# A change to a kernel

A Trainium2 kernel in raw Bass. Each change is traced through the code before it is run; then its result is given, and at the end why.

## The inputs

From the reference program:

~~~python
D_MODEL = 1024
BATCH = 1
SEQ = 256
DEPTH = 2
N_EVEN = (DEPTH + 1) // 2
N_ODD = DEPTH // 2
DN_ALPHA = (2.0 * DEPTH) ** 0.25
DN_BETA = (8.0 * DEPTH) ** -0.25
LN_EPS = 1e-5
NEG = -1e30
Q_BLOCK = 128
GM_WIDTH = D_MODEL // 2
GM_GROUPS = 4
GM_GROUP_DIM = GM_WIDTH // GM_GROUPS
GM_CHUNK = 128
MLA_HEADS = 8
MLA_NOPE = 64
MLA_ROPE = 32
MLA_V = 64
MLA_Q_RANK = D_MODEL // 4
MLA_KV_RANK = D_MODEL // 8
ROPE_BASE = 10000.0
AB_IN = 2 * GM_WIDTH + MLA_Q_RANK + MLA_KV_RANK + MLA_ROPE
AB_MIX = GM_WIDTH + MLA_HEADS * MLA_V
AB_SPLITS = (GM_WIDTH, 2 * GM_WIDTH, 2 * GM_WIDTH + MLA_Q_RANK,
             2 * GM_WIDTH + MLA_Q_RANK + MLA_KV_RANK)
NSA_HEADS = 16
NSA_GROUPS = 2
NSA_HPG = NSA_HEADS // NSA_GROUPS
NSA_DH = 64
NSA_CMP_LEN = 32
NSA_CMP_STRIDE = 16
NSA_CMP_HIDDEN = 256
NSA_SEL_LEN = 64
NSA_TOPK = 8
NSA_SEL_QBLOCK = 64
NSA_WINDOW = 512
NSA_BRANCHES = 3
NSA_KV = NSA_GROUPS * NSA_DH
C_MIX = NSA_HEADS * NSA_DH
NSA_FORCE = 1e4
MOE_GROUPS = 4
TOP_K = 2
def setup_inputs(seed=0):
    out = dict(first_inputs(seed))
    for name, value in second_inputs(seed + 1).items():
        if name != "x":
            out[name + "_2"] = value
    return out
def setup_inputs(seed=0):
    import zlib
    import numpy as np
    out = dict(_drawn_inputs(seed))
    spreads = {}
    factors = {'ab_gm_ln_b': 3.218,
     'ab_mla_q_norm': 4.335,
     'c_gate_b': 2.726,
     'mlstm_b_i_2': 45.608,
     'mlstm_norm_w_2': 3.019,
     'norm_xattn_w_2': 8.0,
     'norm_mem_w_2': 3.113,
     'norm_final_w_2': 8.411}
    for name, (base, spread) in spreads.items():
        noise = np.random.default_rng([zlib.crc32(name.encode()), seed]).standard_normal(out[name].shape)
        drawn = base * np.exp(spread * noise) if base else spread * noise
        out[name] = __import__('jax').numpy.asarray(drawn.astype(out[name].dtype))
    for name, factor in factors.items():
        out[name] = (out[name] * factor).astype(out[name].dtype)
    return out
~~~

## The kernel

This version passes the check below. Parts that the changes do not touch are left out, as marked.

~~~python
import math
from contextlib import ExitStack
import numpy as np
import concourse.bass as bass
from concourse import mybir
F32 = mybir.dt.float32
F32R = mybir.dt.float32r
I32 = mybir.dt.int32
U32 = mybir.dt.uint32
ALU = mybir.AluOpType
ACT = mybir.ActivationFunctionType
AX_X = mybir.AxisListType.X
P = 128
TOK = 256
TT = TOK // P
D = 1024
# ... lines 17 to 25 left out
class Signal:
    def __init__(self, sem):
        self.sem, self.count, self.base = sem, 0, 0
    def up(self, n=1):
        self.count += n
        return self.sem, n
# ... lines 32 to 34 left out
    def now(self):
        return self.sem, self.count
# ... lines 37 to 94 left out
class Core:
# ... lines 96 to 112 left out
    def new_sem(self, name):
        return self.ctx.enter_context(self.nc.semaphore(name))
    def sig(self, name):
        if name not in self.signals:
            self.signals[name] = Signal(self.new_sem(name))
        return self.signals[name]
    def link(self, eng, ins):
# ... lines 120 to 122 left out
        eng.wait_ge(*s.now())
# ... lines 124 to 129 left out
    def join(self, pool=True):
# ... lines 131 to 134 left out
        def _(pe):
            pe.drain().then_inc(*s.up())
            pe.wait_ge(s.sem, total)
        @self.block.scalar
        def _(act):
            act.drain().then_inc(*s.up())
            act.wait_ge(s.sem, total)
        @self.block.vector
        def _(dve):
            dve.drain().then_inc(*s.up())
            dve.wait_ge(s.sem, total)
        if pool:
            @self.block.gpsimd
            def _(pool):
                pool.drain().then_inc(*s.up())
                pool.wait_ge(s.sem, total)
        for x in self.signals.values():
            x.base = x.count
def constants(c):
# ... lines 154 to 157 left out
    c.S, c.S_rounded = c.sb_twice("scores", [P, 2, 8, TOK])
# ... lines 159 to 166 left out
    c.gain, c.bias = c.sb("gain", [P, D]), c.sb("bias", [P, D])
    c.mask = c.sb("mask", [P, TOK])
    c.x = c.sb("x", [P, TT, D])
    c.xT, xl = c.sb_twice("xT", [P, KD, TOK])
# ... lines 171 to 189 left out
    def _(act):
        act.dma_start(c.x[:, :, :], c.arg["x"][0].rearrange("(t p) d -> p t d", p=P)).then_inc(*x_landed.up(16))
        act.wait_ge(*x_landed.now())
# ... lines 193 to 196 left out
    def _(pool):
        for dst, src in items:
            pool.dma_start(dst, src, allow_slow_non_contiguous=True).then_inc(*landed.up(16))
def load_params(c, items):
    landed = c.sig("params_landed")
    @c.block.scalar
    def _(act):
        for dst, src in items:
            act.dma_start(dst, src, allow_slow_non_contiguous=True).then_inc(*landed.up(16))
        act.wait_ge(*landed.now())
def bcast(v, n=P):
    return v.partition_broadcast(n)
def transpose_stage(c, groups, join=True, before=None):
# ... lines 210 to 214 left out
    def _(pe):
        for g, (ins, dst, who) in enumerate(groups):
            if before is not None:
                pe.wait_ge(*before(g))
            if g >= 8:
                w0 = groups[g - 8][2]
                pe.wait_ge(*copied[w0].at(sum(x[2] == w0 for x in groups[:g - 7])))
            for i, a in enumerate(ins):
                last = nc.tensor.transpose(c.psum[0:a.shape[1], g % 8, i * P:(i + 1) * P], a, c.ident[:, :])
            last.then_inc(*turned.up())
# ... lines 225 to 237 left out
    def _(act):
        copies(act, "act", lambda d, s: nc.scalar.activation(d, s, ACT.Copy))
    @c.block.vector
    def _(dve):
        copies(dve, "dve", nc.vector.tensor_copy)
    if join:
        c.join()
def split_copy(c, name, eng, dst, src, ready, high, done):
# ... lines 246 to 249 left out
    else:
        done_now = done.up()
        eng.wait_ge(high.sem, high.base + done.count - done.base)
        c.nc.vector.tensor_tensor(lo, src, hi.bitcast(F32), ALU.subtract).then_inc(*done_now)
def rows_to_columns(c, src, dst, n, join=True):
# ... lines 255 to 264 left out
def norm_stage(c, items, join=True, done=None):
# ... lines 266 to 287 left out
    def _(act):
        for j, it in enumerate(items):
            n = it["src"].shape[1]
            act.wait_ge(*have_stats.at(j + 1))
            nc.scalar.activation(c.rstd[:, j, 0:n, :], c.var[:, j, 0:n, :], ACT.Sqrt).then_inc(*have_rstd.up())
# ... lines 293 to 306 left out
                    last = nc.vector.scalar_tensor_tensor(dst, dst, r, it["bias"], ALU.mult, ALU.add)
# ... lines 308 to 324 left out
def rms_scales(c, j, src, gain, y, landed):
# ... lines 326 to 329 left out
    def _(act):
        if landed is not None:
            act.wait_ge(*landed)
        for t in range(TT):
            junk = c.psum[:, 4 * j + 2 * t:4 * j + 2 * t + 2, :].rearrange("p a b -> p (a b)")
            nc.scalar.activation(junk, src[:, t, :], ACT.Square, accum_out=c.stats[:, j, t, 0:1])
        act.drain().then_inc(*summed.up())
    @c.block.vector
    def _(dve):
        if landed is not None:
            dve.wait_ge(*landed)
        for t in range(TT):
            nc.vector.tensor_tensor(y[:, t, :], src[:, t, :], gain, ALU.mult)
        dve.wait_ge(*summed.now())
        nc.vector.tensor_scalar(var, ss, 1.0 / D, RMS_EPS, ALU.mult, ALU.add).then_inc(*rooted.up())
    @c.block.scalar
    def _(act):
        act.wait_ge(*rooted.now())
        nc.scalar.activation(r, var, ACT.Sqrt).then_inc(*rooted.up())
    @c.block.vector
    def _(dve):
        dve.wait_ge(*rooted.now())
        inverse_root(c, r, var, c.newton[:, 0:TT, :])
        for t in range(TT):
            nc.vector.tensor_scalar(c.diag[:, j, t, :], c.ident[:, :], c.rstd[:, j, t, :], None, ALU.mult)
        dve.drain().then_inc(*ready.up())
def rms_columns(c, parts, join=True):
# ... lines 357 to 361 left out
    def _(pe):
        for g, (j, y, dst, k0, t) in enumerate(groups):
            pe.wait_ge(*c.sig(f"rms_diagonal_{j}").now())
            for i in range(4):
                last = nc.tensor.matmul(c.psum[:, bank(g), i * P:(i + 1) * P], y[:, t, (k0 + i) * P:(k0 + i + 1) * P],
                                        c.diag[:, j, t, :], start=True, stop=True)
            last.then_inc(*turned.up())
# ... lines 369 to 378 left out
    def _(act):
        copies(act, 0, lambda d, s: nc.scalar.activation(d, s, ACT.Copy))
    @c.block.vector
    def _(dve):
        copies(dve, 1, nc.vector.tensor_copy)
# ... lines 384 to 387 left out
        self.xT, self.w, self.n0, self.width, self.who, self.take = xT, w, n0, width, who, take
# ... lines 389 to 443 left out
class Step:
    def __init__(self, who, run):
        self.who, self.run = who, run
def split(eng, name, tiles):
    for tile in tiles:
        if tile.s is not None and name not in tile.split_by:
# ... lines 450 to 458 left out
    def _(act):
        split(act, "act", tiles)
    @c.block.vector
    def _(dve):
        split(dve, "dve", tiles)
def projection(c, jobs, join=True, then=None):
# ... lines 465 to 469 left out
    def _(pe):
        for j, job in enumerate(jobs):
            if j >= 4:
                w0 = jobs[j - 4].who
                pe.wait_ge(*taken[w0].at(sum(x.who == w0 for x in jobs[:j - 3])))
            job.multiply(c, pe, j % 4)
# ... lines 476 to 488 left out
    def _(act):
        takes(act, "act")
    @c.block.vector
    def _(dve):
        takes(dve, "dve")
# ... lines 494 to 497 left out
def attention(c, batches, n, dv, q, k, v, out, scale, bias, paired=True, causal=True, gated=None, join=True, ahead=(), weight=None, then=None, between={}, third=None):
    nc = c.nc
    with ExitStack() as ctx:
        if third is None:
            third = c.sb("probs_third", [P, 512], ctx=ctx)[:, :]
    PT = [c.PT[:, 0, :], c.PT[:, 1, :], third]
    S = c.S[:, :, :, :].rearrange("p a (h b) t -> p (a h) b t", h=2)
# ... lines 505 to 593 left out
    def _(dve):
# ... lines 595 to 620 left out
        def prepare(u):
# ... lines 622 to 628 left out
            if gated is not None and nk == TOK:
# ... lines 630 to 633 left out
                dve.wait_ge(*scaled.now())
                dve.drain().then_inc(*probs.up(len(of_unit[u])))
            elif gated is not None:
                nc.vector.scalar_tensor_tensor(dst, sc, scale, gated[0](t, nk), ALU.mult, ALU.mult).then_inc(*scaled.up())
                dve.wait_ge(*scaled.now())
# ... lines 639 to 646 left out
            else:
                if bias is None:
                    nc.vector.tensor_scalar(dst, sc, scale, None, ALU.mult).then_inc(*scaled.up())
                else:
                    nc.vector.scalar_tensor_tensor(dst, sc, scale, bias(t, h, nk), ALU.mult, ALU.add).then_inc(*scaled.up())
                dve.wait_ge(*scaled.now())
# ... lines 653 to 666 left out
MLA_QK = MLA_NOPE + MLA_ROPE
MLA_QR, MLA_KVR = 256, 128
ROPE_BASE = 10000.0
def causal_bias(c):
    def bias(t, h, nk):
# ... lines 672 to 679 left out
def post_norm(c, columns=True):
# ... lines 681 to 683 left out
    def _(dve):
        dve.wait_ge(*landed)
    norm_stage(c, [dict(src=c.x[:, :, :], dst=c.x[:, :, :], kind="ln", eps=LN_EPS, gain=c.gain[:, :],
                        bias=c.bias[:, :])], join=False, done=done)
# ... lines 688 to 703 left out
def ab_mixer(c, cat, ctx, ahead):
# ... lines 705 to 744 left out
    def _(dve):
# ... lines 746 to 748 left out
        dve.wait_ge(*c.sig("mixer_params_landed").now())
# ... lines 750 to 766 left out
    def _(act):
        act.wait_ge(*angles.at(1))
        nc.scalar.activation(trig[:, :, :, :], ang[:, :, :, :], ACT.Sin)
    ws_turned, ws_masked = c.sig("spatial_turned"), c.sig("spatial_masked")
    @c.block.tensor
    def _(pe):
        ws = c.ring.take(pe, arg["ab_gm_ws"][0].rearrange("g t s -> t g s"))
        for g in range(GM_G):
            last = nc.tensor.transpose(c.psum[:, 0, g * P:(g + 1) * P], ws[:, g, :], c.ident[:, :])
        last.then_inc(c.ring.used, 1)
        c.ws_tile = c.ring.tiles
    @c.block.vector
    def _(dve):
        dve.wait_ge(c.ring.used, c.ws_tile)
        nc.vector.tensor_tensor(wsT[:, :, :], c.psum[:, 0, :].rearrange("p (g t) -> p g t", g=GM_G),
                                c.tri01[:, :].unsqueeze(1).broadcast_to([P, GM_G, P]), ALU.mult)
# ... lines 783 to 790 left out
    def _(pe):
        for t in range(TT):
            for g in range(GM_G):
                last = nc.tensor.matmul(c.psum[:, t, g * P:(g + 1) * P], wsT[:, g, :], v[:, t, g * P:(g + 1) * P],
                                        start=True, stop=True)
            last.then_inc(*mixed.up())
    @c.block.vector
    def _(dve):
        for t in range(TT):
            dve.wait_ge(*mixed.at(t + 1))
            for g in range(GM_G):
                s = slice(g * P, (g + 1) * P)
                nc.vector.scalar_tensor_tensor(cat[:, t, s], c.psum[:, t, s], bs[:, g:g + 1], u[:, t, s],
                                               ALU.add, ALU.mult)
# ... lines 805 to 818 left out
    def _(dve):
        nc.vector.memset(vrow[:, :, MLA_H * MLA_V:], 0.0)
        kr = low[:, :, MLA_QR + MLA_KVR:]
        for t in range(TT):
            cos, sin = (trig[:, i, t, :].unsqueeze(1).broadcast_to([P, MLA_H, half]) for i in (1, 0))
            q = qrow[:, t, :, MLA_NOPE:]
            rope(c, (q[:, :, 0:half], q[:, :, half:]), cos, sin,
                 [x[:, :].rearrange("p (h d) -> p h d", h=MLA_H) for x in tmp], None)
            rope(c, (kr[:, t, 0:half], kr[:, t, half:]), trig[:, 1, t, :], trig[:, 0, t, :], [x[:, 0:half] for x in tmp], None)
            dve.drain()
            nc.vector.tensor_copy(krow[:, t, :, MLA_NOPE:], kr[:, t, :].unsqueeze(1).broadcast_to([P, MLA_H, MLA_ROPE]))
# ... lines 830 to 833 left out
    attention(c, [(t, 0) for t in range(TT)], MLA_H, MLA_V, ahead=ahead(),
# ... lines 835 to 837 left out
              scale=MLA_QK ** -0.5, bias=causal_bias(c), paired=False)
NSA_H, NSA_G, NSA_D = 16, 2, 64
# ... lines 840 to 845 left out
def nsa_mixer(c, cat, ctx, ahead):
# ... lines 847 to 895 left out
    def input_low(dve):
        dve.wait_ge(*high.at(1))
        nc.vector.tensor_tensor(parts[1], c.xT[:, :, :], c.xh[:, :, :].bitcast(F32), ALU.subtract).then_inc(*c.sig("input_split").up())
    projection(c, [
        Step("act", lambda act: nc.scalar.activation(c.xh[:, :, :], c.xT[:, :, :], ACT.Copy).then_inc(*high.up())),
# ... lines 901 to 912 left out
    def _(dve):
        dve.wait_ge(*c.sig("mixer_params_landed").now())
# ... lines 915 to 929 left out
    def _(pe):
        pe.wait_ge(*c.sig("blocks_padded").now())
        pe.wait_ge(*c.sig("mixer_params_landed").now())
        pe.wait_ge(*built.at(2))
        for i, name in enumerate(("c_w_ck1", "c_w_cv1")):
            src = k_tiles(arg[name][0])
            for m in range(2):
                w1 = c.ring.take(pe, src[:, :, m * P:(m + 1) * P])
                for j in range(pair):
                    first = (i * pair + j) * at_j
                    last = nc.tensor.matmul(c.psum[:, 2 * i + m, 0:P], w1[:, j, :], block_rows[:, first:first + P],
# ... lines 941 to 956 left out
    def _(act):
        act.wait_ge(c.ring.used, c.cmp_tile)
        for i in range(2):
            last = nc.scalar.activation(hid[:, i], c.psum[:, 2 * i:2 * i + 2, 0:NSA_G * NCMP], ACT.Gelu_apprx_tanh)
        act.drain().then_inc(*squashed.up())
        act.wait_ge(*built.at(3))
        nc.scalar.activation(gates[:, :, :], gates[:, :, :], ACT.Sigmoid)
    @c.block.vector
    def _(dve):
        dve.wait_ge(*compressed.at(3))
        nc.vector.tensor_copy(kc[0:64, :], c.psum[0:64, 4, 0:NSA_G * NCMP])
        nc.vector.tensor_copy(kc[64:128, :], c.psum[64:128, 5, 0:NSA_G * NCMP])
        for g in range(NSA_G):
            nc.vector.tensor_copy(vc[:, g, :], c.psum[0:NCMP, 6 + g, 0:NSA_D])
# ... lines 971 to 975 left out
    def _(pe):
        for t in range(TT):
            for h in range(NSA_H):
                g, a = h // NSA_HPG, h % 2
                rows = slice(a * 64, a * 64 + 64)
                last = nc.tensor.matmul(c.psum[:, 2 * a + t, (h // 2) * NCMP:(h // 2 + 1) * NCMP],
                                        qT[rows, h // 2, t * P:(t + 1) * P], kc[rows, g * NCMP:(g + 1) * NCMP], start=True, stop=True)
        last.then_inc(*scored.up())
    @c.block.vector
    def _(dve):
        dve.wait_ge(*scored.at(1))
        for t in range(TT):
            for a in range(2):
                nc.vector.scalar_tensor_tensor(
                    sc[:, t, a:NSA_H:2, :], c.psum[:, 2 * a + t, 0:8 * NCMP].rearrange("p (h n) -> p h n", n=NCMP), NSA_D ** -0.5,
                    ends[:, t, :].unsqueeze(1).broadcast_to([P, 8, NCMP]), ALU.mult, ALU.add)
        dve.drain()
        c.dve(nc.vector.tensor_reduce(red[:, :, :], sc[:, :, :, :], AX_X, ALU.max))
        nc.vector.tensor_tensor(sc[:, :, :, :], sc[:, :, :, :], red[:, :, :].unsqueeze(3).broadcast_to([P, TT, NSA_H, NCMP]),
# ... lines 995 to 998 left out
        c.dve(nc.vector.tensor_tensor(sc[:, :, :, :], sc[:, :, :, :], red[:, :, :].unsqueeze(3).broadcast_to([P, TT, NSA_H, NCMP]), ALU.mult))
        nc.vector.tensor_tensor(sc[:, :, :, :], sc[:, :, :, :], ends01[:, :, :].unsqueeze(2).broadcast_to([P, TT, NSA_H, NCMP]),
                                ALU.mult).then_inc(*softened.up())
    @c.block.scalar
    def _(act):
        act.wait_ge(*in_exp.at(1))
        nc.scalar.activation(sc[:, :, :, :], sc[:, :, :, :], ACT.Exp).then_inc(*exped.up())
# ... lines 1006 to 1025 left out
    def _(dve):
        for j in range(4):
# ... lines 1028 to 1034 left out
            gt = gates[:, t, g * 8:g * 8 + 8].unsqueeze(2).broadcast_to([P, 8, NSA_D])
# ... lines 1036 to 1038 left out
    branches = ((2, vs, osel), (3, vwg, cat))
# ... lines 1040 to 1043 left out
    def add(dve, t, b, h, written):
# ... lines 1045 to 1047 left out
        dve.wait_ge(*written.now())
        c.dve(nc.vector.tensor_tensor(o, o, (oc, osel)[branch][:, t, at], ALU.add))
    attention(c, [(t, (branch, g)) for g in range(NSA_G) for branch in range(2) for t in (1, 0)], NSA_HPG, NSA_D,
# ... lines 1051 to 1054 left out
              scale=NSA_D ** -0.5, bias=causal_bias(c), ahead=ahead(), weight=gate, then=add)
# ... lines 1056 to 1066 left out
def stream_ffn(c, n, start, then, ctx):
# ... lines 1068 to 1160 left out
    def steps(eng, step):
        step(0, 0)
        if loops:
            with eng.Fori(0, loops) as i:
                for j in range(FIRST, FIRST + U):
                    step(j, i)
        for j in rest:
            step(j, 0)
    @c.block.scalar
    def _(act):
        def step(j, i):
# ... lines 1172 to 1180 left out
        steps(act, step)
        split(act, "act", then)
    @c.block.vector
    def _(dve):
        def step(j, i):
# ... lines 1186 to 1195 left out
        steps(dve, step)
        split(dve, "dve", then)
        add(dve, n - 1, 0)
    gate_squashed.count += n
    hidden_ready.count += n
    added.count += 2 * n
    c.join()
def logits_stage(c, wr, br, n, logits, again=None):
# ... lines 1204 to 1206 left out
    def _(pe):
        pe.wait_ge(*c.sig("router_params_landed").now())
        pe.wait_ge(*c.sig("router_padded").now())
        for t in range(TT):
            for k in range(KD):
                last = nc.tensor.matmul(c.psum[:, t, 0:P], c.xT[:, k, t * P:(t + 1) * P], wr[:, k, :],
                                        start=(k == 0), stop=(k == KD - 1))
        last.then_inc(*ready.up())
    @c.block.vector
    def _(dve):
        dve.wait_ge(*c.sig("router_params_landed").now())
        dve.wait_ge(*ready.at(1))
        if again is not None:
            m = again.shape[2]
            nc.vector.tensor_tensor(again, c.psum[:, 0:TT, 0:m], br[:, 0:m].unsqueeze(1).broadcast_to([P, TT, m]), ALU.add)
        c.dve(nc.vector.tensor_tensor(logits, c.psum[:, 0:TT, 0:n], br.unsqueeze(1).broadcast_to([P, TT, n]), ALU.add))
class SplitExpert:
    def __init__(self, c, p0, per, chunks, xg, squashed, hidden, outT, landed, used):
# ... lines 1225 to 1229 left out
        flat = c.xT[:, :, :].rearrange("p k t -> p (k t)")
# ... lines 1231 to 1236 left out
        self.rows = c.xT[:, :, :].rearrange("p k t -> p (k t)")[:, 1024:2048]
# ... lines 1238 to 1242 left out
        self.base = {x: x.count for x in self.halves + (self.window_low, self.windowed, self.rows_act, self.rows_dve, self.rows_turned)}
        self.base[c.sig("hidden_ready")], self.base[c.sig("gate_squashed")] = c.sig("hidden_ready").count + 1, c.sig("gate_squashed").count
    def count(self, n):
        for x in self.base:
            if x not in (self.c.sig("hidden_ready"), self.c.sig("gate_squashed")):
                x.count += n * (2 * self.chunks if x in self.halves else 1)
# ... lines 1249 to 1253 left out
    def up(self, j):
        return self.gate(j) + 1
# ... lines 1256 to 1261 left out
    def tensor(self, pe, i, wait_written, spare):
# ... lines 1263 to 1278 left out
        def third(j, between=None):
# ... lines 1280 to 1282 left out
            for h in range(2):
# ... lines 1284 to 1289 left out
                if between and h == 0:
                    between()
# ... lines 1292 to 1295 left out
        for j in range(chunks):
# ... lines 1297 to 1303 left out
            third(j, (lambda: turn(chunks - 1)) if j == chunks - 2 else None)
# ... lines 1305 to 1317 left out
        before = q - HIGHS if q >= HIGHS else q - HIGHS + 3 * self.chunks - self.per
# ... lines 1319 to 1461 left out
class SmallExperts:
    W = 64
    def __init__(self, c, p0, n, unroll, xg, outT, twice, tiles, landed, used, cnt, off):
# ... lines 1465 to 1471 left out
        flat = c.xT[:, :, :].rearrange("p k t -> p (k t)")
# ... lines 1473 to 1485 left out
        self.base = {x: x.count for x in self.each}
    def count(self):
        for x, each in self.each.items():
            x.count += each * self.n
# ... lines 1490 to 1497 left out
    def by_width(self, eng, x, i, small, wide):
        count = eng.value_load(self.cnt[0:1, bass.ds(x + self.unroll * i, 1)], min_val=0, max_val=TOK)
        with eng.If(count < self.W + 1):
# ... lines 1501 to 1534 left out
    def third(self, pe, x):
# ... lines 1536 to 1570 left out
    def tensor(self, pe):
        for x in range(-1, self.n):
# ... lines 1573 to 1578 left out
            if x >= 0:
                self.by_width(pe, x, 0, lambda: self.third(pe, x), lambda: self.wide_third(pe, x))
# ... lines 1581 to 1670 left out
    def steps(self, eng, step):
        turns = (self.n - 4) // self.unroll
        for x in range(-3, 1):
            step(eng, x, 0)
        with eng.Fori(0, turns) as i:
            for x in range(1, 1 + self.unroll):
                step(eng, x, i)
        for x in range(1 + turns * self.unroll, self.n):
            step(eng, x, 0)
# ... lines 1680 to 1698 left out
def split_rows(c, rows):
# ... lines 1700 to 1704 left out
    def _(act):
        nc.scalar.activation(high, rows, ACT.Copy).then_inc(*rounded.up())
    @c.block.vector
    def _(dve):
        dve.wait_ge(*rounded.now())
        nc.vector.tensor_tensor(low, rows, high.bitcast(F32), ALU.subtract).then_inc(*c.sig("rows_split").up())
    return high, low
def sparse_experts(c, n, chunks, unroll, narrow, rows, oh, pw, gate, up, down, outT, alpha, ctx, params=(), meanwhile=None):
# ... lines 1713 to 1745 left out
    def _(pool):
        c.pool(nc.gpsimd.iota(iota_i, pattern=[[1, SLOTS]], base=0, channel_multiplier=0))
        nc.gpsimd.tensor_copy(iota, iota_i).then_inc(*iotas.up())
        nc.gpsimd.memset(xg[:, :, SLOTS:], 0.0)
    @c.block.vector
    def _(dve):
# ... lines 1752 to 1765 left out
        c.dve(nc.vector.tensor_tensor(prod[:, :, :, :], oh[:, :, :, :], place[:, :, :].unsqueeze(2).broadcast_to([P, TT, 2, n]), ALU.mult))
# ... lines 1767 to 1782 left out
    def _(pe):
# ... lines 1784 to 1790 left out
        pe.wait_ge(*c.sig("rows_split").now())
# ... lines 1792 to 1797 left out
        for k in range(KD):
            if k == 6:
                pe.wait_ge(*spread_act.now())
                pe.wait_ge(*spread_dve.now())
# ... lines 1802 to 1807 left out
        pe.wait_ge(*copied.now())
# ... lines 1809 to 1814 left out
    def _(dve):
        dve.wait_ge(*spread_turned.now())
        nc.vector.tensor_copy(spread[:, 2:4, :].rearrange("p s t -> p (s t)"), c.psum[:, 7, :]).then_inc(spread_dve.sem, 1)
        for k in range(0, KD, 2):
            dve.wait_ge(*gathered.at(k + 1))
            last = nc.vector.tensor_copy(xg[:, k, 0:SLOTS], c.psum[:, k, :])
            if k == 0:
                last.then_inc(copied.sem, 1)
        dve.wait_ge(*slots_summed.now())
        nc.vector.tensor_copy(slot_w[:, :], c.psum[:, 0, 0:SLOTS // P])
    @c.block.scalar
    def _(act):
        act.wait_ge(*spread_turned.now())
        nc.scalar.activation(spread[:, 0:2, :].rearrange("p s t -> p (s t)"), c.psum[:, 6, :], ACT.Copy).then_inc(spread_act.sem, 1)
        for k in range(1, KD, 2):
            act.wait_ge(*gathered.at(k + 1))
            nc.scalar.activation(xg[:, k, 0:SLOTS], c.psum[:, k, :], ACT.Copy)
# ... lines 1832 to 1859 left out
    def landed(pe, tile, i):
        q = tile % RING
        sem, count = full(tile)
        pe.wait_ge(sem, turn_loads[q] * i + count)
    def used(eng, tile, i):
        eng.wait_ge(ring.used, (per * unroll) * i + (tile + 1))
    def nth(signal, k, i, step):
        return signal.sem, step * i + (signal.base + 1 + k)
    def by_width(eng, x, i, body):
        e = x + unroll * i
        count = eng.value_load(cnt_i[0:1, bass.ds(e, 1)], min_val=0, max_val=TOK)
        with eng.If(count < narrow + 1):
# ... lines 1872 to 1882 left out
        def _(pe):
            small.tensor(pe)
        @c.block.scalar
        def _(act):
            small.scalar(act)
        @c.block.vector
        def _(dve):
            small.vector(dve)
# ... lines 1891 to 1893 left out
        def _(pe):
            for e in range(n):
                by_width(pe, 0, e, lambda w: way.tensor(pe, e, lambda: pe.wait_ge(*nth(written, e, 0, 0)), spare) if w == narrow
                         else way.wide_tensor(pe, e, wide_x, spare))
        @c.block.scalar
        def _(act):
            o = offset(act, 0, 0)
            way.high(act, 0, 0)
            way.window_high(act, 0, o)
            way.high(act, 1, 0)
            for e in range(n):
                here, o = o, offset(act, 0, e + 1) if e + 1 < n else None
                following = None if o is None else (lambda: way.window_high(act, e + 1, o))
                by_width(act, 0, e, lambda w: way.scalar(act, e, gate_squashed, following) if w == narrow
                         else way.wide_scalar(act, e, here, wide_x, written, hidden_ready, gate_squashed, following, spare))
# ... lines 1909 to 1922 left out
    if ahead:
        small_streams()
        small.count()
    else:
        split_streams()
        way.count(n)
        gate_squashed.count += n * chunks * 2
        hidden_ready.count += n * chunks * 2 + 1
        written.count += n + 1
# ... lines 1932 to 1965 left out
    def _(act):
        for g in range(2 * (SLOTS // P)):
            s, h = g // 2, g % 2
            act.wait_ge(*slots_turned.at(g + 1))
            nc.scalar.activation(rows_high[:, s, h, :], c.psum[:, 4 + g % 4, :], ACT.Copy, scale=slot_w[:, s:s + 1]).then_inc(*slots_high.up())
    @c.block.vector
    def _(dve):
        for g in range(2 * (SLOTS // P)):
            s, h = g // 2, g % 2
            dve.wait_ge(*slots_high.at(g + 1))
            nc.vector.scalar_tensor_tensor(rows_low[:, s, h, :], c.psum[:, 4 + g % 4, :], slot_w[:, s:s + 1],
                                           rows_high[:, s, h, :].bitcast(F32), ALU.mult, ALU.subtract).then_inc(*slots_low.up())
        for t in range(TT):
            dve.wait_ge(*mixed.at(t + 1))
            nc.vector.scalar_tensor_tensor(c.x[:, t, :], c.x[:, t, :], alpha,
                                           c.psum[:, 2 * t:2 * t + 2, :].rearrange("p h n -> p (h n)"), ALU.mult, ALU.add)
# ... lines 1982 to 1992 left out
    def _(pool):
        c.nc.gpsimd.memset(wr[:, :, n:], 0.0).then_inc(*c.sig("router_padded").up())
    return wr, br
def route_hier(c, layer, params, ctx):
# ... lines 1997 to 2012 left out
    def _(pool):
        nc.gpsimd.iota(iota_i[:, :], pattern=[[1, 8]], base=0, channel_multiplier=0).then_inc(*iotas.up())
    @c.block.vector
    def _(dve):
        nc.vector.memset(g8[:, :, :], -3e38)
        dve.wait_ge(*iotas.now())
        nc.vector.tensor_copy(iota[:, :], iota_i[:, :])
        dve.drain()
# ... lines 2021 to 2024 left out
    def _(dve):
# ... lines 2026 to 2035 left out
        c.dve(nc.vector.tensor_tensor(prod[:, :, :, :], lg[:, :, MOE_G:].rearrange("p t (g e) -> p t g e", g=MOE_G),
                                      ohg[:, :, :].unsqueeze(3).broadcast_to([P, TT, MOE_G, MOE_E]), ALU.mult))
# ... lines 2038 to 2049 left out
        for a in range(2):
            nc.vector.tensor_tensor(oh[:, :, a, :].rearrange("p t (g e) -> p t g e", g=MOE_G),
                                    ohg[:, :, :].unsqueeze(3).broadcast_to([P, TT, MOE_G, MOE_E]),
                                    oh8[:, :, a, :].unsqueeze(2).broadcast_to([P, TT, MOE_G, MOE_E]), ALU.mult)
        dve.drain()
    @c.block.scalar
    def _(act):
        act.wait_ge(*c.sig("router_centred").at(1))
        nc.scalar.activation(eg[:, :, :], eg[:, :, :], ACT.Exp)
        nc.scalar.activation(behind[:, :, :], behind[:, :, :], ACT.Exp)
        act.drain().then_inc(*exped.up())
    def weigh(dve):
        nc.vector.tensor_tensor(eg[:, :, :], lg[:, :, 0:MOE_G], first[:, :, 0:1].broadcast_to([P, TT, MOE_G]), ALU.subtract)
# ... lines 2063 to 2072 left out
def hier_moe(c, layer, router, meanwhile):
    nc, arg = c.nc, c.arg
    router_params, ctx = router
    with ctx:
        oh, pw, parts = route_hier(c, layer, router_params, ctx)
        one = lambda v: (lambda e, j: v[bass.ds(e, 1)].rearrange("a p k f -> (a p) k f"))
        sparse_experts(c, MOE_G * MOE_E, 1, 6, 128, parts, oh, pw,
# ... lines 2080 to 2083 left out
                       [(c.gain[:, :], bcast(arg["ln2_g"][layer])), (c.bias[:, :], bcast(arg["ln2_b"][layer]))], meanwhile)
ML_H, ML_D, FX_H, FX_D = 4, 64, 8, 64
ML_W, CF_W, FX_W = ML_H * ML_D, D // 4, FX_H * FX_D
ML_K, CF_K = 4, 31
Z_V, Z_O, Z_IF, Z_GLU = 2 * ML_W, 3 * ML_W, 4 * ML_W, 4 * ML_W + 2 * ML_H
Z_FQ = Z_GLU + 2 * CF_W
Z_FF = Z_FQ + 3 * FX_W
def pre_norm(c, gain):
    rms_scales(c, 0, c.x, gain, c.scaled, c.sig("gain_landed").now())
    rms_columns(c, [(0, c.scaled, c.xs)], join=False)
HV, HF = ML_W, FX_W // 2
# ... lines 2095 to 2105 left out
def hybrid_buffers(c, layer, ctx):
    arg = c.arg
    sb = lambda name, shape, dt=F32: c.sb(f"h{layer}_" + name, shape, dt, ctx)
    NT = 2 * ML_W // P
# ... lines 2110 to 2115 left out
    cf_in = sb("cf_in", [P, 2, CF_K - 1 + TOK])
    qk, cf = sb("qk", [P, NT, TOK]), sb("cf", [P, 2, TOK])
    mw, mb = sb("mw", [P, NT, ML_K]), sb("mb", [P, NT])
    cw, cb = sb("cw", [P, 2, CF_K]), sb("cb", [P, 2])
    vo = sb("vo", [P, TT, 2 * ML_W])
    fq, fk, fv = sb("fq", [P, FX_H // 2, TOK]), sb("fk", [P, FX_H // 2, TOK]), sb("fv", [P, TT, FX_W + FX_D])
    gates, gb = sb("gates", [P, TT, 2 * ML_H + FX_H]), sb("gb", [P, 2 * ML_H + FX_H])
    norm_w, ln_w, ln_b = sb("norm_w", [P, ML_W]), sb("ln_w", [P, CF_W]), sb("ln_b", [P, CF_W])
# ... lines 2124 to 2128 left out
    load_ahead(c, "mixer_params_landed", [
        (mw[:, i, :], arg["mlstm_conv_w_2"][layer][:, i * P:(i + 1) * P].rearrange("k p -> p k")) for i in range(NT)] + [
        (mb[:, :], arg["mlstm_conv_b_2"][layer].rearrange("(c p) -> p c", p=P))] + [
        (cw[:, i, :], arg["conf_conv_w_2"][layer][:, i * P:(i + 1) * P].rearrange("k p -> p k")) for i in range(2)] + [
# ... lines 2133 to 2137 left out
    return qk_in, qk, cf_in, cf, sg, mw, mb, cw, cb, vo, fq, fk, fv, \
        gates, gb, norm_w, ln_w, ln_b, lf, ab, F, A, dm, df, mneg, floor
def hybrid_mixer(c, layer, cat, buffers, claims, ahead):
    nc, arg = c.nc, c.arg
    NT, NH = 2 * ML_W // P, ML_H + FX_H
    qk_in, qk, cf_in, cf, sg, mw, mb, cw, cb, vo, fq, fk, fv, \
# ... lines 2144 to 2149 left out
    scaled_copy = lambda dst: (lambda r: nc.scalar.activation(dst, r, ACT.Copy, scale=FX_D ** -0.5))
    pad, cpad = ML_K - 1, CF_K - 1
    padded = c.sig("conv_padded")
    abs_ready, log_ready, lf_ready = c.sig("gate_abs"), c.sig("gate_log"), c.sig("log_forget_ready")
    sums_taken, max_ready = c.sig("forget_sums_taken"), c.sig("decay_max")
    step, convolved = c.sig("conv_step"), c.sig("convolved")
# ... lines 2156 to 2162 left out
    def gate_bias(dve):
        dve.wait_ge(*c.sig("mixer_params_landed").now())
        dve.drain()
        c.dve(nc.vector.tensor_tensor(gates[:, :, :], gates[:, :, :], gb[:, :].unsqueeze(1).broadcast_to([P, TT, 2 * ML_H + FX_H]), ALU.add))
        nc.vector.scalar_tensor_tensor(ab[:, :, :], zf, -1.0, zf, ALU.mult, ALU.max).then_inc(*abs_ready.up())
    def gate_logs(act):
        act.wait_ge(*abs_ready.at(1))
        c.act(nc.scalar.activation(ab[:, :, :], ab[:, :, :], ACT.Exp, scale=-1.0))
        nc.scalar.activation(ab[:, :, :], ab[:, :, :], ACT.Ln, bias=c.ones[:, 0:1]).then_inc(*log_ready.up())
# ... lines 2172 to 2183 left out
    def decay_rows(h0):
        def fill(pe, banks):
            if h0 == 0:
                pe.wait_ge(*c.sig("results_taken_dve").at(3))
            for a in range(4):
                for s in range(TT):
                    at = (a % 2) * TOK + s * P
                    last = nc.tensor.matmul(banks[:, a // 2, at:at + P], A[:, s, h0 + a:h0 + a + 1].broadcast_to([P, P]),
# ... lines 2192 to 2210 left out
            for a in range(2):
                c.dve(nc.vector.tensor_tensor(mneg[:, t, 2 * a:2 * a + 2], mneg[:, t, 2 * a:2 * a + 2], F[:, t, a:ML_H:2], ALU.max))
        nc.vector.tensor_scalar(mneg[:, :, :], mneg[:, :, :], -1.0, None, ALU.mult).then_inc(*max_ready.up())
    def convolve(dve, taps, n, x, acc, wt, b):
        for k in taps:
            for i in range(n):
                if k:
                    dve.wait_ge(step.sem, step.count - n + 1)
                src = x[:, i, k:k + TOK]
                last = nc.vector.tensor_scalar(acc[:, i, :], src, wt[:, i, 0:1], b[:, i:i + 1], ALU.mult, ALU.add) if k == 0 else \
                    nc.vector.scalar_tensor_tensor(acc[:, i, :], src, wt[:, i, k:k + 1], acc[:, i, :], ALU.mult, ALU.add)
                last.then_inc(*step.up())
    def convolve_qk(dve):
        dve.wait_ge(*padded.at(1))
# ... lines 2225 to 2233 stand in the diff
        act.wait_ge(*max_ready.at(1))
        for t in range(TT):
            for pos in range(ML_H):
                d = decay(dm, ML_H, t)[:, pos, :]
                nc.scalar.activation(d, d, ACT.Exp, bias=mneg[:, t, pos:pos + 1])
# ... lines 2239 to 2245 stand in the diff
        Cols(c.xs, w, Z_FQ + 256, 256, "act", scaled_copy(fq[:, 2:4, :])),
        Cols(c.xs, w, Z_FQ + FX_W, 256, "act", cp(fk[:, 0:2, :])),
        Cols(c.xs, w, Z_FQ + FX_W + 256, 256, "act", cp(fk[:, 2:4, :])),
        Step("act", decay_exps),
        Rows(c.xs, w, Z_FQ + 2 * FX_W, HF, "act", cp(fv[:, :, 0:HF]))]
    jobs = [
        Rows(c.xs, w, Z_V + HV, HV + 2 * ML_H, "dve", take_edge(vo[:, :, HV:], 0, 2 * ML_H)),
        Rows(c.xs, w, Z_FF - HF, HF + FX_H, "dve", take_edge(fv[:, :, HF:FX_W], 2 * ML_H, 2 * ML_H + FX_H)),
        Step("dve", gate_bias),
        Cols(c.xs, w, 0, 256, "act", cp(qk_in[:, 0:2, pad:])),
        Step("act", gate_logs),
        Step("dve", log_forget),
        Cols(c.xs, w, 256, 256, "act", cp(qk_in[:, 2:4, pad:])),
        Own(sum_products, "dve", take_sums),
        Cols(c.xs, w, Z_GLU, 256, "act", cp(cf_in[:, :, cpad:])),
# ... lines 2261 to 2263 left out
        Step("dve", decay_maxima), more[0], Step("dve", convolve_qk)] + (
        glu[:2] + more[1:2] + glu[2:3] + more[2:3] + glu[3:4] + more[3:4] + glu[4:5] + more[4:])
    adopt(jobs, claims)
    c.join(pool=False)
    @c.block.gpsimd
    def _(pool):
        pool.wait_ge(*c.sig("rms_turned").now())
    load_ahead(c, "gain_landed", [(c.bias[:, :], bcast(arg["norm_xattn_w_2"][layer])),
                                  (c.gain[:, :], bcast(arg["norm_mem_w_2"][layer]))])
    @c.block.gpsimd
    def _(pool):
        nc.gpsimd.memset(qk_in[:, :, 0:pad], 0.0)
        nc.gpsimd.memset(cf_in[:, :, 0:cpad], 0.0)
# ... lines 2277 to 2283 stand in the diff
              q=lambda t, b, i: fq[half(i), i // 2, t * P:(t + 1) * P], k=lambda b, i, nk: fk[half(i), i // 2, 0:nk],
# ... lines 2285 to 2291 stand in the diff
        nc.scalar.activation(og, og, ACT.Sigmoid)
    attention(c, [(t, 0) for t in range(TT)], ML_H, ML_D, ahead=ahead(),
# ... lines 2294 to 2300 stand in the diff
    nc = c.nc
    hm, og = vo[:, :, 0:ML_W], vo[:, :, ML_W:]
    heads = lambda x: x.rearrange("p t (h d) -> p t h d", d=ML_D)
    conf = cat[:, :, ML_W:ML_W + CF_W]
    squares = c.scaled[:, 0, 0:TT * ML_W].rearrange("p (t d) -> p t d", t=TT)
    NR = TT * ML_H + TT
    var, rstd, newton = (x.rearrange("p j n a -> p (j n a)")[:, 0:NR] for x in (c.var[:, 0:2], c.rstd[:, 0:2], c.stats[:, 2:4]))
    turned, squared, summed, rooted = c.sig("conv_turned"), c.sig("heads_squared"), c.sig("variances_ready"), c.sig("variance_roots")
    normed, made, mixed = c.sig("conv_normed"), c.sig("conv_squashed"), c.sig("heads_mixed")
    columns, high, low = c.sig("columns_turned"), c.sig("columns_high"), c.sig("columns_low")
    order = (4, 6, 2, 0)
    ready = {4: None, 6: None, 2: made, 0: mixed}
    @c.block.tensor
    def _(pe):
        for t in range(TT):
            for i in range(2):
                last = nc.tensor.transpose(c.psum[:, t, i * P:(i + 1) * P], cf[:, i, t * P:(t + 1) * P], c.ident[:, :])
            last.then_inc(*turned.up())
        for x, k in enumerate(order):
            if ready[k] is not None:
                pe.wait_ge(*ready[k].at(1))
            for j in range(2):
                for t in range(TT):
                    last = nc.tensor.transpose(c.psum[:, 4 + x, (2 * j + t) * P:(2 * j + t + 1) * P],
                                               cat[:, t, (k + j) * P:(k + j + 1) * P], c.ident[:, :])
# ... lines 2326 to 2329 left out
    def _(act):
# ... lines 2331 to 2333 left out
        nc.scalar.activation(squares, cat[:, :, 0:ML_W], ACT.Square).then_inc(*squared.up())
# ... lines 2335 to 2343 left out
    def _(dve):
# ... lines 2345 to 2348 left out
        for t in range(TT):
            dve.wait_ge(*turned.at(t + 1))
            nc.vector.bn_stats(c.bn[:, t, 0, :], c.psum[:, t, 0:CF_W])
# ... lines 2352 to 2355 left out
        nc.vector.tensor_reduce(newton[:, 0:TT * ML_H], squares.rearrange("p t (h d) -> p (t h) d", d=ML_D), AX_X, ALU.add)
        dve.drain()
        nc.vector.tensor_scalar(var[:, TT * ML_H:], c.stats[:, 0, 0:TT, 1], RMS_EPS, None, ALU.add)
        nc.vector.tensor_scalar(var[:, 0:TT * ML_H], newton[:, 0:TT * ML_H], 1.0 / ML_D, RMS_EPS, ALU.mult, ALU.add)
        dve.drain().then_inc(*summed.up())
        for t in range(TT):
            nc.vector.scalar_tensor_tensor(conf[:, t, :], c.psum[:, t, 0:CF_W], c.stats[:, 0, t, 0:1], ln_w[:, :], ALU.subtract, ALU.mult)
        nc.vector.tensor_tensor(hm, cat[:, :, 0:ML_W], norm_w[:, :].unsqueeze(1).broadcast_to([P, TT, ML_W]), ALU.mult)
# ... lines 2364 to 2369 left out
        c.dve(nc.vector.tensor_tensor(heads(hm), heads(hm), rstd[:, 0:TT * ML_H].rearrange("p (t h) -> p t h", t=TT).unsqueeze(3).broadcast_to(
            [P, TT, ML_H, ML_D]), ALU.mult))
        nc.vector.tensor_tensor(cat[:, :, 0:ML_W], hm, og, ALU.mult).then_inc(*mixed.up())
# ... lines 2373 to 2375 left out
XA_H, XA_D = 4, 128
XA_W = XA_H * XA_D
def cross_attention(c, layer, before, after):
    nc, arg = c.nc, c.arg
    with ExitStack() as ctx:
# ... lines 2381 to 2392 left out
        rms_scales(c, 1, mem, c.gain[:, :], rows, c.sig("mem_landed").now())
        projection(c, before, then=lambda: claim(c, jobs))
        rms_scales(c, 0, c.x, c.bias[:, :], c.scaled, c.sig("gain_landed").now())
        rms_columns(c, [(1, rows, memT), (0, c.scaled, c.xs)])
        load_ahead(c, "gain_landed", [
            (c.bias[:, :], bcast(arg["norm_ffn_w_2"][layer])),
# ... lines 2399 to 2401 left out
        attention(c, [(t, 0) for t in range(TT)], XA_H, XA_D, ahead=claim(c, jobs),
# ... lines 2403 to 2405 left out
                  scale=XA_D ** -0.5, bias=None, paired=False, causal=False)
# ... lines 2407 to 2416 left out
def dense_ffn(c, start):
    with ExitStack() as ctx:
        pre_norm(c, c.bias[:, :])
# ... lines 2420 to 2423 left out
def flat_moe(c, layer):
    nc, arg = c.nc, c.arg
    with ExitStack() as ctx:
# ... lines 2427 to 2436 left out
        rms_scales(c, 0, c.x, c.bias[:, :], c.scaled, c.sig("gain_landed").now())
        rms_columns(c, [(0, c.scaled, c.xT)], join=False)
        @c.block.vector
        def _(dve):
            for t in range(TT):
                nc.vector.tensor_scalar(rows[:, t, :], c.scaled[:, t, :], c.rstd[:, 0, t, :], None, ALU.mult)
        @c.block.gpsimd
        def _(pool):
            nc.gpsimd.memset(zero[:, :], 0.0)
            nc.gpsimd.memset(wr[:, :, EXP2:], 0.0).then_inc(*c.sig("router_padded").up())
            nc.gpsimd.iota(iota_i[:, :], pattern=[[1, 8]], base=0, channel_multiplier=0)
        c.join()
        @c.block.vector
        def _(dve):
            nc.vector.tensor_copy(iota[:, :], iota_i[:, :])
            dve.drain()
# ... lines 2453 to 2476 left out
        def _(act):
            act.wait_ge(*c.sig("router_centred").at(1))
            nc.scalar.activation(e1[:, :, :], e1[:, :, :], ACT.Exp).then_inc(*exped.up())
# ... lines 2480 to 2545 left out
def build(nc, arg, out):
    with ExitStack() as ctx:
# ... lines 2548 to 2550 left out
        c.block = ctx.enter_context(nc.Block(no_gpsimd_drain=True))
        constants(c)
        rows_to_columns(c, c.x, c.xs, KD, join=False)
        def stages():
            for layer, mixer in enumerate((ab_mixer, nsa_mixer)):
                with ExitStack() as m:
                    cat = c.sb(f"cat{layer}", [P, TT, D], ctx=m)
                    jobs = residual_jobs(c, c.xs, arg[("ab_w_o", "c_w_o")[layer]][0], DN_ALPHA)
                    mixer(c, cat, m, lambda: claim(c, jobs))
                    load_ahead(c, "norm_params_landed", [(c.gain[:, :], bcast(arg["ln1_g"][layer])),
                                                         (c.bias[:, :], bcast(arg["ln1_b"][layer]))])
                    rows_to_columns(c, cat, c.xs, KD)
# ... lines 2563 to 2574 left out
            for layer in range(DEPTH):
                with ExitStack() as m:
                    cat = c.sb(f"cat{2 + layer}", [P, TT, D], ctx=m)
                    gain = c.gain[:, :]
                    if layer == 0:
                        gain = cat[:, 0, :]
# ... lines 2581 to 2585 left out
                    hybrid_mixer(c, layer, cat, hybrid_params, claims, lambda: claim(c, jobs))
# ... lines 2587 to 2598 left out
        rms_scales(c, 0, c.x, c.gain[:, :], res, c.sig("gain_landed").now())
# ... lines 2600 to 2602 left out
        def _(dve):
            nc.vector.tensor_scalar(res[:, 0, :], res[:, 0, :], c.rstd[:, 0, 0, :], None, ALU.mult).then_inc(*scaled.up())
        @c.block.scalar
        def _(act):
            act.wait_ge(*c.sig("rms_diagonal_0").now())
            c.act(nc.scalar.activation(res[:, 1, :], res[:, 1, :], ACT.Copy, scale=c.rstd[:, 0, 1, :]))
            act.dma_start(out_rows[:, 1, :], res[:, 1, :]).then_inc(*stored.up(16))
            act.wait_ge(*scaled.at(1))
            act.dma_start(out_rows[:, 0, :], res[:, 0, :]).then_inc(*stored.up(16))
            act.wait_ge(*stored.now())
# ... lines 2613 to 2630 left out
~~~

## The check

Each version is built for the chip and then run in the instruction-level simulator with its race detector on. The run must end, and the outputs must be finite and agree with the reference within bounds. A version can fail by a data race, a semaphore race, a deadlock, NaN or inf, wrong values, a read of memory that it has not written, or a refusal by the build. The simulator fills memory that was never written with NaN and refuses most reads of bytes that still belong to an earlier tile. The race detector takes semaphore waits and drains, with what follows from them, as order. Queue order serves between TensorE's matmuls and transposes, except in the row-tile case below; on another engine it does not order a compute instruction's write after an earlier compute instruction's read, whatever the distance. It also counts as data races, when nothing orders them, two engines on one PSUM bank and 32-partition quadrant, reads included; two matmuls from different row tiles of one tiling mode into one bank and quadrant; and two Pool instructions in which different Q7 cores both read or both write the same 16 partitions, the cores being counted from each operand's start partition. A wait on an engine's compute instruction covers its earlier compute instructions. Most reads of SBUF or PSUM bytes last written under another tensor's name are refused, padding included.

## Change 1, to the kernel above

~~~diff
--- before.py
+++ after.py
@@ -2225,9 +2225,17 @@
         dve.wait_ge(*taken_act.at(2))
         convolve(dve, range(ML_K), NT, qk_in, qk, mw, mb)
         dve.drain().then_inc(*convolved.up())
+    POOL_TAPS = 20
+    late, product = cat[:, :, ML_W:ML_W + CF_W], c.xT[:, 2:4, :]
+    gated, pool_step, pool_conv = c.sig("glu_gated"), c.sig("pool_conv_step"), c.sig("pool_convolved")
     def gate_glu(dve):
         dve.wait_ge(*taken_act.at(4))
         c.dve(nc.vector.tensor_tensor(cf_in[:, :, cpad:], cf_in[:, :, cpad:], sg[:, :, :], ALU.mult))
+        dve.drain().then_inc(*gated.up())
+    def add_late(dve):
+        dve.wait_ge(step.sem, step.count)
+        dve.wait_ge(*pool_conv.now())
+        nc.vector.tensor_tensor(cf[:, :, :], cf[:, :, :], late, ALU.add)
     def taps_glu(k0, k1):
         return lambda dve: convolve(dve, range(k0, k1), 2, cf_in, cf, cw, cb)
     def decay_exps(act):
@@ -2239,7 +2247,7 @@
         nc.scalar.activation(floor[:, :, :], mneg[:, :, :], ACT.Exp)
         act.wait_ge(*convolved.at(1))
         nc.scalar.activation(qk[:, :, :], qk[:, :, :], ACT.Silu)
-    glu = [Step("dve", gate_glu)] + [Step("dve", taps_glu(k, min(k + 4, CF_K))) for k in range(0, CF_K, 4)]
+    glu = [Step("dve", gate_glu)] + [Step("dve", taps_glu(k, min(k + 4, CF_K))) for k in range(0, POOL_TAPS, 4)]
     more = [
         Rows(c.xs, w, Z_V, HV, "act", cp(vo[:, :, 0:HV])),
         Cols(c.xs, w, Z_FQ, 256, "act", scaled_copy(fq[:, 0:2, :])),
@@ -2277,7 +2285,21 @@
         nc.gpsimd.memset(fv[:, :, FX_W:], 0.0)
         pool.drain().then_inc(*padded.up())
     projection(c, jobs, join=False)
-    c.join()
+    @c.block.gpsimd
+    def _(pool):
+        pool.wait_ge(*padded.now())
+        pool.wait_ge(*gated.now())
+        for k in range(POOL_TAPS, CF_K):
+            x, w1 = cf_in[:, :, k:k + TOK], cw[:, :, k:k + 1].broadcast_to([P, 2, TOK])
+            if k == POOL_TAPS:
+                nc.gpsimd.tensor_tensor(late, x, w1, ALU.mult).then_inc(*pool_step.up())
+            else:
+                nc.gpsimd.tensor_tensor(product, x, w1, ALU.mult).then_inc(*pool_step.up())
+                pool.wait_ge(*pool_step.now())
+                nc.gpsimd.tensor_tensor(late, late, product, ALU.add).then_inc(*pool_step.up())
+                pool.wait_ge(*pool_step.now())
+        pool.drain().then_inc(*pool_conv.up())
+    c.join(pool=False)
     half = lambda i: slice((i % 2) * 64, (i % 2) * 64 + 64)
     third = c.xT[:, 0:2, :].rearrange("p k t -> p (k t)")
     attention(c, [(t, 0) for t in range(TT)], FX_H, FX_D,
@@ -2285,7 +2307,7 @@
               v=lambda b, i, s: fv[:, s, i * FX_D:i * FX_D + P],
               out=lambda t, b: cat[:, t, ML_W + CF_W:].rearrange("p (h d) -> p h d", h=FX_H),
               scale=1.0, bias=lambda t, h, nk: decay(df, FX_H, t)[:, 4 * h:4 * h + 4],
-              between={2: glu[5].run, 3: glu[6].run}, third=third)
+              between={2: glu[5].run}, third=third)
     og = vo[:, :, ML_W:]
     @c.block.scalar
     def _(act):
@@ -2294,7 +2316,7 @@
               q=lambda t, b, i: qk[half(i), i // 2, t * P:(t + 1) * P], k=lambda b, i, nk: qk[half(i), 2 + i // 2, 0:nk],
               v=lambda b, i, s: vo[:, s, i * ML_D:i * ML_D + P],
               out=lambda t, b: cat[:, t, 0:ML_W].rearrange("p (h d) -> p h d", h=ML_H),
-              scale=ML_D ** -0.5, bias=None, between={2: glu[7].run, 3: glu[8].run}, third=third,
+              scale=ML_D ** -0.5, bias=None, between={3: add_late}, third=third,
               gated=(lambda t, nk: decay(dm, ML_H, t), lambda t: floor[:, t, :]))
     hybrid_tail(c, cat, cf, vo, norm_w, ln_w, ln_b)
 def hybrid_tail(c, cat, cf, vo, norm_w, ln_w, ln_b):
~~~

### Trace

1. The diff, hunk by hunk.
 - Hunk 1 adds `POOL_TAPS = 20`, the views `late = cat[:, :, 256:512]` and `product = c.xT[:, 2:4, :]` (both [128, 2, 256] fp32), three signals, a drain that raises `gated`, and `add_late`.
 - Hunk 2 shortens `glu` to taps 0..19.
 - Hunk 3 replaces the full join after `projection(c, jobs, join=False)` with a Pool loop over taps 20..30 and `c.join(pool=False)`. It touches `cf_in`, `cw`, `late`, `product`, `pool_step` and `pool_conv`.
 - Hunk 4 drops `glu[6]` from the first attention's `between`.
 - Hunk 5 replaces `glu[7]` and `glu[8]` with `{3: add_late}` in the second attention.

2. Tap bookkeeping. `range(0, 20, 4)` gives 0, 4, 8, 12, 16, so `glu` has gate_glu at index 0 and five tap steps at indices 1..5. The job list takes `glu[:2]`, `glu[2:3]`, `glu[3:4]` and `glu[4:5]`, that is, the gate and taps 0..15. `glu[5]`, taps 16..19, runs in the first attention. Pool takes 20..30, eleven taps. All 31 taps are covered once and no index overruns. The bias `cb` enters once, at k = 0.

3. Operand legality of the Pool instructions. `cf_in[:, :, k:k + TOK]` at k = 30 ends at column 286, exactly CF_K - 1 + TOK = 286. `cw[:, :, k:k+1].broadcast_to([P, 2, TOK])` is [128, 2, 256] with step 0 last. Every operand is in SBUF and starts at partition 0, so each Q7 core works on its own 16 partitions in every operand. No PSUM operand appears. This closes.

4. Order inside the Pool loop. At k = 20, `late` is written and `pool_step` becomes 1. At k = 21, `product` is written (2); `pool.wait_ge(*pool_step.now())` waits for 2, which covers the k = 20 write; the add writes `late` (3) and is waited for. At k = 22 the product overwrite comes after the wait for 3, so the previous add has finished reading it. The middle trip k = 25 raises 10 and 11. The last, k = 30, raises 20 and 21, then waits. The drain raises `pool_conv`. The chain is ordered by its own waits.

5. Inputs of the loop. The pad columns come from `nc.gpsimd.memset(cf_in[:, :, 0:cpad], 0.0)`, followed by the `padded` drain, which Pool waits on. The gated columns come from DVE in `gate_glu`, whose new `dve.drain().then_inc(*gated.up())` is awaited. `cw` landed before `gate_bias`, which waits for `mixer_params_landed` earlier on DVE, so `gated` carries that order too. DVE convolution steps only read `cf_in` alongside Pool. No fault here.

6. Is `late` free? The first attention writes `cat[:, t, ML_W + CF_W:]`, columns 512 and up, and the second writes columns 0..255. Columns 256..511 are untouched by both. In layer 0, `gain = cat[:, 0, :]` is read by DVE in the norm, before that engine reaches `gate_glu`; the drain in `gated` orders that read before Pool's write. This is clean.

7. Is `product` free at the time Pool writes it? In its new loop Pool waits only for `padded` and `gated` before that write. In the job list `gate_glu` sits at `glu[:2]`, ahead of `more[1:2]`, `more[2:3]`, `more[3:4]` and `more[4:]`. The jobs among those later entries are `Cols(c.xs, w, Z_FQ, ...)`, the other fq and fk jobs, and `Rows(c.xs, w, Z_FQ + 2 * FX_W, HF, ...)`. Each contracts over the input `c.xs` on TensorE. The question is whether `c.xs` occupies the bytes of `c.xT`.

8. The allocation is `c.xT, xl = c.sb_twice("xT", [P, KD, TOK])`, the same helper that gives `c.S, c.S_rounded` as two names for one buffer. So `xl` is the second view of the xT buffer. The low half of the split input is its natural use: nsa's `input_low` computes `parts[1]` from `c.xT[:, :, :]` minus `c.xh[:, :, :].bitcast(F32)`, with `c.xh` the high half. The line that builds `c.xs` is left out. The printed names put `c.xh` and `xl` in it, so the low input of k-tiles 2 and 3 lies exactly in `c.xT[:, 2:4, :]`.

9. The old use of the same buffer agrees with this. `third = c.xT[:, 0:2, :]` is handed to attention only after the join that follows the projection, when `c.xs` is dead. The new `product` write is issued before that join, gated by one DVE step in the middle of the job list.

10. Search for an order between PE and Pool. `gate_glu` waits `taken_act.at(4)`, which is an ACT take of an earlier job. It says that job's matmuls are finished and nothing about `more[1:]`. PE waits for bank takes four jobs back and for weights; none of its printed waits names `pool_step` or `pool_conv`. Pool's first product write, at k = 21, waits on nothing from PE after `gated`. So the PE reads of the low input for the fq, fk and fv jobs and Pool's write of the same columns have no path in either direction. It is a write after read or a read after write, depending on timing. If Pool wins, the low part becomes a convolution product and the projections are also wrong.

11. Does the join rescue it? `c.join(pool=False)` drains PE, ACT and DVE only, and the Pool loop stands before it in Pool's queue. The projection's matmuls therefore remain unordered against the loop.

12. Remaining places. `add_late` waits `step.count` and `pool_conv.now()`; Pool's loop depends only on earlier events, so no cycle forms. DVE's share of `cf` is complete after taps 16..19. `third` uses tiles 0..1 of xT, disjoint from `product` in tiles 2..3. `add_late` comes in the second attention, before the tail's transposes of `cf`; that attention has its default `join=True`, which orders it.

13. Weighing. Space, shapes, tap coverage, semaphores and `late` hold. The one fault is the scratch buffer: Pool writes `c.xT[:, 2:4, :]` while TensorE still reads the low half of `c.xs` for later projection jobs. It is unordered on every schedule, so the race detector should meet it before the output comparison. A residual doubt is the omitted line that defines `c.xs`. The forecast is a data race between the Pool product write and the projection matmul reads.

Verdict before the run: it fails with a data race (chance of passing: 8 in 100).

### Result

The version failed with a data race.

~~~text
RaceCondition: Single-core race (core 0)
WRITE(xT) without proper synchronization with prior op READ(xT_rounded) which is PE instruction #5236, but this WRITE is only synchronized with PE instructions through #5227.
Prior Instruction I-17867 :  PE Matmult out=[dt.float32@psum_set+2048:[[4096, 128], [1, 256]]] in=[dt.float32r@weights_high_rounded_set+4608:[[6144, 128], [1, 256]], dt.float32r@xT_rounded_set+512:[[2048, 128], [1, 128]]] start_tensor_calc=False stop_tensor_calc=False tile_size=(128, 128) tile_position=(0, 0) 
Current Instruction I-18442 :  PL TensorTensor out=[dt.float32@xT_set+512:[[2048, 128], [1, 512]]] in=[dt.float32@h0_cf_in_set+21:[[572, 128], [286, 2], [1, 256]], dt.float32@h0_cw_set+21:[[62, 128], [31, 2], [0, 256]]] op=AluOpType.mult  update:S[pool_conv_step]++1
~~~

## Trying a fix

Step 10 found this fault: PE #5236 reads `xT_rounded` from element 512, k-tile 2, and Pool's I-18442 writes `xT` there at k = 21, synchronized only through #5227. The repair must hold the first `product` write until the last projection take, which follows its matmuls.

~~~diff
--- before.py
+++ after.py
@@ -2294,4 +2294,5 @@
             if k == POOL_TAPS:
                 nc.gpsimd.tensor_tensor(late, x, w1, ALU.mult).then_inc(*pool_step.up())
+                pool.wait_ge(*taken_act.now())
             else:
                 nc.gpsimd.tensor_tensor(product, x, w1, ALU.mult).then_inc(*pool_step.up())
~~~

The last job, `Rows(c.xs, w, Z_FQ + 2 * FX_W, HF, "act", ...)`, is taken on ACT, and `taken_act.now()` after `projection` should count that take. It follows all projection matmuls, so the overlap is ordered. No ACT take needs this Pool loop, so no cycle forms. Later ACT increments follow the counted ones. The left-out counting of takes and the narrower join, which may hide a second race, are the remaining risks. Chance of passing: 85 in 100.

The patched version passed the check.

The run confirms that with `pool.wait_ge(*taken_act.now())` before the first `product` write the check finds no race; the patched version was not run on a chip. The patch cures the fault. It gives up the overlap of taps 21 to 30 with the later projection jobs, and waits for ACT's last take, which follows the last matmul. The try says that the repair must wait for that take; an order after the last matmul that reads these bytes would be enough. That the count covers every take was a guess at left-out lines.

## Why change 1 failed

The rule comes from the check's text: waits and drains, with what follows from them, order two engines, and PE's queue order does not reach Pool. Before the change the printed code of `hybrid_mixer` had no Pool write in these bytes. `third`, its printed scratch in the same buffer, covers only k-tiles 0 and 1 and was used after a full `c.join()`.

A chip could be harmed too: the overview page of the Trainium skill calls unsynchronised access to the same memory by two engines a real hazard.

The trace in hindsight. The forecast was right. Steps 8 and 10 decided it. Step 11 is false in one detail: it places the Pool loop before the join in Pool's queue, but with `pool=False` the join puts nothing in that queue; its conclusion, that the join does not help, stands. Step 7 lists the jobs after `gate_glu` but omits `more[0]`, which stands before it in the list, is likely not covered by `gated`, and is likely the job named. Step 8 rested on the left-out definition of `c.xs`. The message settles that matmuls read these bytes as `xT_rounded`; it does not settle whether they hold the low part. The patched version passed, so no second fault showed.

To carry over. When work moves to another engine ahead of a join and borrows scratch, look up every name of those bytes, such as the second one from `sb_twice`, and check that its first write is ordered after every other engine's earlier reads and writes under each name.
